# A change to a kernel

A Trainium2 kernel in raw Bass. Each change is traced through the code before it is run; then its result is given, and at the end why.

## The inputs

From the reference program:

~~~python
D_MODEL = 1024
BATCH = 1
SEQ = 256
DEPTH = 1
DEC_BATCH = 8
DEC_SEQ = 8
PAST_LEN = 2048
PAGE_SIZE = 128
DN_HEADS = 8
DN_DK = 128
DN_DV = 128
DN_CONV = 4
DN_CHUNK = 64
GM_WIDTH = 1024
GM_GROUPS = 8
GM_CHUNK = 128
N_EXPERTS = 32
TOP_K = 4
D_EXPERT = 1024
SWIGLU_LIMIT = 7.0
SWIGLU_ALPHA = 1.702
MOE_BLOCK = 128
PLE_DIM = 256
EPS = 1e-6
QK_W = DN_HEADS * DN_DK
V_W = DN_HEADS * DN_DV
QKV_W = 2 * QK_W + V_W
IN_SIZES = (QKV_W, DN_HEADS, DN_HEADS, V_W, GM_WIDTH, GM_WIDTH, D_MODEL, D_MODEL)
IN_COLS = sum(IN_SIZES)
kernel_name = 'hybrid_gdn_chunkmlp_moe_step'
~~~

The reference program's inputs, by name, type and shape:

~~~text
x_prompt: float32 [1, 256, 1024]
x_sample: float32 [8, 8, 1024]
state_delta: float32 [1, 8, 8, 128, 128]
state_conv: float32 [1, 8, 3, 3072]
p_prompt: float32 [1, 1, 256, 256]
p_sample: float32 [1, 8, 8, 256]
norm1_g: float32 [1, 1024]
w_in: float32 [1, 1024, 8208]
conv_w: float32 [1, 4, 3072]
a_log: float32 [1, 8]
dt_bias: float32 [1, 8]
dn_norm_g: float32 [1, 128]
w_proj_a: float32 [1, 1024, 1024]
gm_ln_g: float32 [1, 1024]
gm_ln_b: float32 [1, 1024]
gm_ws: float32 [1, 8, 128, 128]
gm_bs: float32 [1, 8, 128]
w_proj_b: float32 [1, 1024, 1024]
w_out: float32 [1, 1024, 1024]
norm2_g: float32 [1, 1024]
router_w: float32 [1, 1024, 32]
router_b: float32 [1, 32]
moe_w1: float32 [1, 32, 1024, 2048]
moe_b1: float32 [1, 32, 2048]
moe_w2: float32 [1, 32, 1024, 1024]
moe_b2: float32 [1, 32, 1024]
norm3_g: float32 [1, 1024]
ple_w: float32 [1, 256, 1024]
ple_gate_w: float32 [1, 1024, 1024]
final_norm_g: float32 [1024]
~~~

## The kernel

This version passes the check below. Parts that the changes do not touch are left out, as marked.

~~~python
from contextlib import ExitStack
import numpy as np
import concourse.bass as bass
from concourse import mybir
F32 = mybir.dt.float32
BF16 = mybir.dt.bfloat16
I32 = mybir.dt.int32
U32 = mybir.dt.uint32
ALU = mybir.AluOpType
ACT = mybir.ActivationFunctionType
AX = mybir.AxisListType
P = 128
D = 1024
KD = D // P
SEQ, DB, DS = 256, 8, 8
TOK = SEQ + DB * DS
TILES = ((0, 128), (128, 128), (256, 64))
H = 8
QKV = 3 * D
FT = QKV // P
TAPS = 4
G = 8
NE, TOPK = 32, 4
SLOTS = 64
MAXB = NE + TOK * TOPK // SLOTS
PLE = 256
EPS = 1e-6
LIMIT, ALPHA = 7.0, 1.702
COL_AB, COL_GATE, COL_U, COL_V, COL_MA, COL_MB = 3072, 3088, 4112, 5136, 6160, 7184
HB = 64
LEVELS = (7, 7, 3)
FAR = 16384.0
CONST = {}
# ... lines 34 to 58 left out
CONSTS = _constants()
NCONST = CONSTS.shape[1]
def hybrid_layer(nc, t):
    ctx = ExitStack()
    with ctx:
        sems = {}
        def sem(name):
            if name not in sems:
                sems[name] = ctx.enter_context(nc.semaphore(name))
            return sems[name]
        arena_words = 53000
        arena = ctx.enter_context(nc.sbuf_tensor("arena", [P, arena_words], F32))
        top = [0]
        def region(words):
            at = top[0]
            top[0] += words
            assert top[0] <= arena_words, top[0]
            return at
        def view(at, *dims):
            n = int(np.prod(dims))
            v = arena[:, at:at + n]
            if len(dims) == 1:
                return v
            names = "abcd"[:len(dims)]
            return v.rearrange(f"p ({' '.join(names)}) -> p {' '.join(names)}",
                               **{k: d for k, d in zip(names, dims)})
        UNIT = 4096
        slot_at = [region(UNIT) for _ in range(6)]
        FRONT_SLOTS = 2
        scratch = slot_at[4]
        cst_at = region(NCONST)
        x_at = region(3 * D)
        hT_at = region(KD * TOK)
        qkv_at = region(FT * TOK)
# ... lines 93 to 97 left out
        def cst(name, rows=P, cols=None):
            at, n = CONST[name]
            return arena[0:rows, cst_at + at:cst_at + at + (n if cols is None else cols)]
        ident = cst("ident")
# ... lines 102 to 112 left out
        ZW = 3 + SEQ + DB * (3 + DS)
        CW = ZW - 3
# ... lines 115 to 120 left out
        sc_rows = view(v_at, QKV)
# ... lines 122 to 124 left out
        def heads(at):
            return view(at, H, P)
        DBm, _, mT, X, XT, W, rT, r = [heads(scratch + i * 1024) for i in range(8)]
# ... lines 128 to 135 left out
        GR, S, S0x = [heads(big_at + i * 1024) for i in range(3)]
# ... lines 137 to 141 left out
        WT = view(scratch + 5120, G, P)
# ... lines 143 to 150 left out
        def small(*dims):
            n = int(np.prod(dims))
            v = view(sm[0], *dims) if len(dims) > 1 else arena[:, sm[0]:sm[0] + n]
            sm[0] += n
            assert sm[0] <= small_at + 1100
            return v
        wab = small(KD, 16)
        rows_in = small(P)
        colsT = small(P)
        ssq = small(3)
        rstd = small(3)
# ... lines 162 to 180 left out
        def moe(*dims):
            n = int(np.prod(dims))
            if mo[0] < big_at and mo[0] + n > v_at:
                mo[0] = big_at
            v = view(mo[0], *dims) if len(dims) > 1 else arena[:, mo[0]:mo[0] + n]
            mo[0] += n
            assert mo[0] <= small_at
            return v
        h2T = moe(KD, TOK)
        h2 = moe(3, D)
# ... lines 191 to 231 left out
        LAST_BANKS = (6, 0, 2)
        PLE_BANKS = (4, 5, 6, 7, 2)
        ple_moved = y_sb[0:64]
        assert mo[0] <= small_at, (mo[0], small_at)
        ps = ctx.enter_context(nc.psum_tensor("ps", [P, 8, 512], F32))
        pj = [ps[:, 0, :], ps[:, 1, :]]
        def pair(b, n=P):
            return ps[:, b:b + 2, :].rearrange("p a (h c) -> p (a h) c", c=P)[:, :, 0:n]
        G01, G23, G45 = (lambda n=P: pair(2, n)), (lambda n=P: pair(4, n)), (lambda n=P: pair(6, n))
        def blocks64(bank):
            return ps[:, bank, :].rearrange("p (h c) -> p h c", c=HB)
        def masks_before(tt):
            return sum(min(n, 6) for n in LEVELS[:tt])
# ... lines 245 to 251 left out
        NCH = len(chunk_src)
        C_GATE, C_U, C_V, C_MA, C_MB, C_PA, C_PB, C_WO = 6, 8, 10, 12, 14, 16, 18, 20
        landed = [sem(f"weights_landed{s}") for s in range(6)]
        used = [sem(f"weights_used{s}") for s in range(6)]
        N_QKV, N_AB, N_GATE, N_U, N_V, N_MA, N_MB, N_YA, N_YB, N_WO, N_END = (
# ... lines 257 to 262 left out
        def bank_wait(pe, n):
            if n >= 2:
                pe.wait_ge(bank_free[n % 2], n // 2)
        def evacuated(eng, n):
            eng.wait_ge(bank_free[n % 2], n // 2 + 1)
        def chunk_wait(eng, c):
            eng.wait_ge(landed[c % FRONT_SLOTS], 16 * (c // FRONT_SLOTS + 1))
        before = [len([c for c in range(NCH) if c % FRONT_SLOTS == s]) for s in range(6)]
        uslot = [(u + 2) % 6 for u in range(6)]
        class Chain:
            def __init__(self, eng, s):
                self.eng, self.s, self.n = eng, s, 0
            def __call__(self, ins):
                self.n += 1
                ins.then_inc(self.s, 1)
            def wait(self):
                self.eng.wait_ge(self.s, self.n)
            def link(self, ins):
                self(ins)
                self.wait()
        block = ctx.enter_context(nc.Block())
        @block.sync
        def _(sp):
            sp.dma_start(arena[:, cst_at:cst_at + NCONST], t["consts"]).then_inc(sem("consts_in"), 16)
            sp.dma_start(x[:, 0:2, :], t["x_prompt"][0].rearrange("(a p) d -> p a d", p=P)).then_inc(sem("x_in"), 16)
            sp.dma_start(x[0:64, 2, :], t["x_sample"].rearrange("b s d -> (b s) d")).then_inc(sem("x_in"), 16)
            sp.dma_start(rows_in[0:96, :], t["conv_w"][0].rearrange("t (f p) -> (t f) p", p=P)).then_inc(sem("rows_loaded"), 16)
            for i, name in enumerate(("norm1_g", "norm2_g", "norm3_g")):
                sp.dma_start(rows_in[96 + 8 * i:104 + 8 * i, :],
                             t[name][0].rearrange("(k p) -> k p", p=P)).then_inc(sem("rows_loaded"), 16)
            sp.dma_start(rows_in[120:121, :], t["dn_norm_g"]).then_inc(sem("rows_loaded"), 16)
            sp.dma_start(sc_rows[0:24, :], t["state_conv"][0].rearrange("b r n -> (b r) n")).then_inc(sem("rows_loaded"), 16)
            for c in range(FRONT_SLOTS):
                sp.dma_start(slots[c], chunk_src[c]).then_inc(landed[c], 16)
                if c == 0:
                    sp.dma_start(wab, w_in[:, :, COL_AB:COL_AB + 16]).then_inc(sem("ab_in"), 16)
                    sp.dma_start(alog, t["a_log"].broadcast_to([P, H])).then_inc(sem("ab_in"), 16)
                    sp.dma_start(dtb, t["dt_bias"].broadcast_to([P, H])).then_inc(sem("ab_in"), 16)
            def chunk(c):
                sp.wait_ge(proj_done, free_at[c - FRONT_SLOTS])
                sp.dma_start(slots[c % FRONT_SLOTS], chunk_src[c]).then_inc(landed[c % FRONT_SLOTS], 16)
# ... lines 304 to 312 left out
            sp.wait_ge(sem("S0_product"), 2 * H)
# ... lines 314 to 333 left out
            def unit_src(e, u):
                if u < 4:
                    return t["moe_w1"][0, e, u * 256:(u + 1) * 256, :].rearrange("(k p) n -> p k n", p=P)
                return t["moe_w2"][0, e, (u - 4) * 512:(u - 3) * 512, :].rearrange("(k p) n -> p k n", p=P)
            def unit_dst(u):
                return slots[uslot[u]].rearrange("p k n -> p (k n)").rearrange("p (k n) -> p k n", k=2 if u < 4 else 4)
# ... lines 340 to 344 left out
                    sp.wait_ge(sem("merged"), KD)
# ... lines 346 to 377 left out
        def _(pool):
# ... lines 379 to 381 left out
            def fill_old(n):
                if n >= 3:
                    pool.wait_ge(sem("conv_done"), n - 2)
                    pool.wait_ge(sem("last3_done"), 2 * (n - 2))
                pool.wait_ge(sem("old_turned"), n // 4 + 1)
                zs = zpad[n % 3][:, 3 + SEQ:].rearrange("p (b j) -> p b j", b=DB)
                pool.tensor_copy(zs[:, :, 0:3], oldT[:, n, :].rearrange("p (b j) -> p b j", b=DB)).then_inc(sem("old_filled"), 1)
            def keep_last(n):
                evacuated(pool, n)
                zs = zpad[n % 3][:, 3 + SEQ:].rearrange("p (b j) -> p b j", b=DB)
                pool.tensor_copy(last3[:, n, 0:3], zpad[n % 3][:, SEQ:SEQ + 3]).then_inc(sem("last3_done"), 1)
                pool.tensor_copy(last3[:, n, 3:27].rearrange("p (b j) -> p b j", b=DB), zs[:, :, DS:DS + 3]).then_inc(sem("last3_done"), 1)
# ... lines 394 to 404 left out
            def load_state(i):
                pool.dma_start(S0[i % 4], t["state_delta"][0, :, i % H].rearrange("b k v -> k b v")).then_inc(sem(f"S0_in{i % 4}"), 16)
# ... lines 407 to 437 left out
            for h in range(H):
                if h >= 4:
                    pool.wait_ge(sem(f"S0_stored{h % 4}"), 16)
                    load_state(8 + h)
                pool.wait_ge(sem("u_ready"), 3)
                if h >= 2:
                    pool.wait_ge(sem("S0_product"), 2 * (h - 1))
                pool.tensor_tensor([X, XT][h % 2][0:64], W[0:64, h, :].rearrange("p (a c) -> p a c", a=1).broadcast_to([64, DB, P]),
                                   cst("seq8", 64).rearrange("p (a c) -> p a c", c=1).broadcast_to([64, DB, P]),
                                   ALU.mult).then_inc(sem("uexp_ready"), 1)
            pool.wait_ge(sem("o_normed"), 3)
            pool.wait_ge(sem("S0_product"), 2 * H)
            pool.memset(wnat8[0:64], 0.0).then_inc(sem("wnat8_zero"), 1)
            pool.wait_ge(sem("router_in"), 16 * 4)
            for i in range(3):
                pool.wait_ge(sem(f"S0_stored{i}"), 32)
            part0, part1 = b12s[0:NE, :], b12c[0:NE, :]
            link = lambda ins, n: (ins.then_inc(sem("bias_chain"), 1), pool.wait_ge(sem("bias_chain"), n))
            link(pool.tensor_copy(part0, b12[0:NE, :]), 1)
            link(pool.tensor_tensor(b12[0:NE, :], b12[0:NE, :], part0, ALU.subtract), 2)
# ... lines 458 to 464 left out
        def _(pe):
            def mm(out, lhsT, rhs, first, last):
                return pe.matmul(out, lhsT, rhs, start=first, stop=last, skip_group_check=True)
            pe.wait_ge(sem("consts_in"), 16)
            pe.wait_ge(sem("rows_loaded"), 16 * 6)
            pe.transpose(ps[:, 0, 0:121], rows_in[0:121, :], ident[0:121, 0:121]).then_inc(sem("rows_turned"), 1)
            for g in range(6):
                for i in range(4):
                    f = 4 * g + i
                    m = pe.transpose(ps[:, 2 + g, 24 * i:24 * i + 24], sc_rows[0:24, f * P:(f + 1) * P], ident[0:24, 0:24])
                m.then_inc(sem("old_done"), 1)
            pe.wait_ge(sem("xn_ready"), 3)
            pe.wait_ge(sem("cols_ready"), 1)
            for k in range(KD):
                if k >= 2:
                    pe.wait_ge(sem("hT_ready"), k - 1)
                for tt, (t0, tn) in enumerate(TILES):
                    m = pe.transpose(pj[k % 2][:, t0:t0 + tn], x[0:tn, tt, k * P:(k + 1) * P], ident[0:tn, 0:tn])
                m.then_inc(sem("hT_done"), 1)
            def features(n, c, m, rhs):
                chunk_wait(pe, c)
                bank_wait(pe, n)
                for k in range(KD):
                    last = mm(pj[n % 2][:, 0:TOK], slots[c % FRONT_SLOTS][:, k, m * P:(m + 1) * P], rhs[:, k, :], k == 0, k == KD - 1)
                last.then_inc(proj_done, 1)
            def rows(n, c, tt, lhs):
                t0, tn = TILES[tt]
                chunk_wait(pe, c)
                bank_wait(pe, n)
                if tt == 2:
                    for k in range(KD):
                        for g in range(2):
                            last = mm(pj[n % 2][64 * g:64 * g + 64, 0:256], lhs[:, k, t0:t0 + tn],
                                      slots[c % FRONT_SLOTS][:, k, 256 * g:256 * g + 256], k == 0, k == KD - 1)
                    last.then_inc(proj_done, 1)
                    return
                for k in range(KD):
                    last = mm(pj[n % 2][0:tn, :], lhs[:, k, t0:t0 + tn], slots[c % FRONT_SLOTS][:, k, :], k == 0, k == KD - 1)
                last.then_inc(proj_done, 1)
# ... lines 504 to 526 left out
            filled = [N_GATE]
            def fill(count=1):
                for _ in range(count):
                    n = filled[0]
                    filled[0] += 1
                    if n < N_V:
                        features(n, C_GATE + (n - N_GATE) // 4, (n - N_GATE) % 4, hT)
                    elif n < N_MA:
                        rows(n, C_V + (n - N_V) // 3, (n - N_V) % 3, hT)
                    else:
                        features(n, C_MA + (n - N_MA) // 4, (n - N_MA) % 4, hT)
            pe.wait_ge(sem("newrows_ready"), 6)
            pe.wait_ge(sem("g_ready"), 3)
            for tt, (t0, tn) in enumerate(TILES):
                mm(ps[0:tn, 7, 16 * tt:16 * tt + 8], cst("tri8" if tt == 2 else "tri", tn, tn), gg[0:tn, tt, :], True, True)
                m = mm(ps[0:tn, 7, 16 * tt + 8:16 * tt + 16], cst("same8" if tt == 2 else "ones", tn, tn), gg[0:tn, tt, :], True, True)
            m.then_inc(sem("cum_done"), 1)
            fill(3)
            pe.wait_ge(sem("qk_normed"), 2)
            pe.wait_ge(sem("silu_done"), 2 * FT)
            for tt, (t0, tn) in enumerate(TILES):
# ... lines 548 to 639 left out
                pe.wait_ge(sem("u_ready"), tt + 1)
# ... lines 641 to 656 left out
                if tt < 2:
                    fill()
            for h in range(H):
                pe.wait_ge(sem("uexp_ready"), h + 1)
                if h >= 2:
                    pe.wait_ge(sem("S0_new"), h - 1)
                elif h == 1:
                    pe.wait_ge(sem("o_ready"), 3)
                for a in range(2):
                    mm(ps[:, [6, 4][h % 2] + a, :], kd[0:64, h, :], [X, XT][h % 2][0:64, 4 * a:4 * a + 4, :], True, True).then_inc(sem("S0_product"), 1)
                if h % 4 == 3:
                    fill()
# ... lines 669 to 694 left out
            pe.wait_ge(sem("merged"), KD)
# ... lines 696 to 698 left out
            pe.wait_ge(sem("xn_ready"), 6)
# ... lines 700 to 735 left out
            def select(value):
                pe.wait_ge(sem("psel_ready"), value)
                for tt, (t0, tn) in enumerate(TILES):
                    for g in range(2):
                        m = mm(ps[64 * g:64 * g + 64, 3, :], Psel[0:tn, tt, :], h2[0:tn, tt, 512 * g:512 * g + 512], tt == 0, tt == 2)
                m.then_inc(sem("sel_done"), 1)
            def turn_rows(value):
                pe.wait_ge(sem("xsel_ready"), value)
                for j in range(4):
                    m = pe.transpose(ps[:, 5, P * j:P * j + P], xsel[:, P * j:P * j + P], ident)
                m.then_inc(sem("xT_done"), 1)
            def combine(tt, y_value, free_value):
                t0, tn = TILES[tt]
                if tt == 0:
                    pe.wait_ge(sem("ysb_ready"), y_value)
                    pe.wait_ge(sem("pgT_ready"), y_value)
                pe.wait_ge(sem("comb_free"), free_value)
                for g in range(2):
                    m = mm(ps[:, 6 + g, :], PgT[64 * g:64 * g + 64, t0:t0 + P], y_sb[64 * g:64 * g + 64, :], True, True)
                m.then_inc(sem("comb_done"), 1)
# ... lines 756 to 762 left out
            with pe.Fori(0, nb) as b:
# ... lines 764 to 784 left out
                        m = mm(ps[64 * g:64 * g + 64, part, :], Ebc[0:96, :], b12s[0:96, c0:c0 + 512], False, True)
                m.then_inc(sem("hid_done"), 1)
                select(b + 2)
                turn_rows(b + 2)
                pe.wait_ge(sem("act_ready"), b + 1)
                for j in range(4):
                    m = pe.transpose(ps[:, 4, P * j:P * j + P], a_sb[:, P * j:P * j + P], ident)
                m.then_inc(sem("actT_done"), 1)
                pe.wait_ge(sem("actT_ready"), b + 1)
                for u in range(4, 6):
                    s = uslot[u]
                    w = slots[s].rearrange("p k n -> p (k n)").rearrange("p (k n) -> p k n", k=4)
# ... lines 797 to 810 left out
                m.then_inc(sem("pgT_done"), 1)
            pe.wait_ge(sem("ysb_ready"), nb + 1)
            pe.wait_ge(sem("pgT_ready"), nb + 1)
            for tt, (t0, tn) in enumerate(TILES):
                pe.wait_ge(sem(("comb_free", "hid_free", "xsel_ready")[tt]), (nb * 3 + 1, nb + 1, nb + 1)[tt])
# ... lines 816 to 827 left out
            def ple_products(n, bank, lhsT, weights, kn):
                tt = min(n // 2, 2)
                t0, tn = TILES[tt]
                for k in range(kn):
                    if tt < 2:
                        m = mm(ps[:, bank, :], lhsT[:, k, t0:t0 + tn], weights(k, n % 2), k == 0, k == kn - 1)
                    else:
                        for g in range(2):
                            m = mm(ps[64 * g:64 * g + 64, bank, :], lhsT[:, k, t0:t0 + tn], weights(k, g), k == 0, k == kn - 1)
                return m
            for n in range(5):
                if n == 2:
                    pe.wait_ge(sem("comb_free"), nb * 3 + 2)
                elif n == 4:
                    pe.wait_ge(sem("comb_free"), nb * 3 + 4)
                ple_products(n, PLE_BANKS[n], pT, lambda k, g: wp[:, k, 512 * g:512 * g + 512], 2).then_inc(sem("ple_done"), 1)
            pe.wait_ge(sem("xn_ready"), 9)
            for k in range(KD):
                if k >= 2:
# ... lines 847 to 851 left out
            for half in range(2):
                pe.wait_ge(landed[uslot[half]], 16 * (before[uslot[half]] + NE + 1))
            for n in range(5):
                if n >= 2:
                    pe.wait_ge(sem("ple_sig_ready"), n - 1)
                ple_products(n, n % 2, h3T, lambda k, g: slots[uslot[g]][:, k, :], KD).then_inc(sem("ple_done"), 1)
        @block.scalar
        def _(act):
            ch = Chain(act, sem("act_chain"))
            ACTF = nc.scalar.activation
            act.wait_ge(sem("x_in"), 32)
            act.wait_ge(sem("consts_in"), 16)
            act.wait_ge(sem("zeroed"), 4)
            for tt, (t0, tn) in enumerate(TILES):
                ch(ACTF(view(qkv_at + tt * D, D)[0:tn], x[0:tn, tt, :], ACT.Square, accum_out=ssq[0:tn, tt:tt + 1]))
            ch.wait()
            ACTF(rstd, ssq, ACT.Sqrt, bias=cst("eps"), scale=1.0 / D).then_inc(sem("rms_ready"), 1)
            act.wait_ge(sem("cols_ready"), 1)
            for k in range(KD):
                act.wait_ge(sem("hT_done"), k + 1)
                ACTF(hT[:, k, :], pj[k % 2][:, 0:TOK], ACT.Copy, scale=g1[:, k:k + 1]).then_inc(sem("hT_ready"), 1)
            def silu_part(n):
                act.wait_ge(sem("conv_done"), n + 1)
                if n >= 2:
                    act.wait_ge(sem("silu_done"), 2 * (n - 1))
                ACTF(sg[n % 2][:, 0:CW], cv[n % 2][:, 0:CW], ACT.Sigmoid).then_inc(sem("sig_done"), 1)
            act.wait_ge(sem("pool_zeroed"), 3)
            for n in range(FT):
# ... lines 880 to 884 left out
                ACTF(zs[:, :, 3:3 + DS], pj[n % 2][:, SEQ:TOK].rearrange("p (b j) -> p b j", b=DB), ACT.Copy)
                ACTF(zpad[n % 3][:, 3:3 + SEQ], pj[n % 2][:, 0:SEQ], ACT.Copy).then_inc(bank_free[n % 2], 1)
                if n:
                    silu_part(n - 1)
# ... lines 889 to 904 left out
            def keep(count=1):
                for _ in range(count):
                    n = left[0]
                    left[0] += 1
                    act.wait_ge(proj_done, n + 1)
                    if N_V <= n < N_MA:
                        half, tt = divmod(n - N_V, 3)
                        if n == N_V:
                            act.wait_ge(sem("qk_normed"), 2)
                        if tt < 2:
                            m = ACTF(vtok[:, tt, 512 * half:512 * half + 512], pj[n % 2], ACT.Copy)
                        else:
                            for g in range(2):
                                c0 = 512 * half + 256 * g
                                m = ACTF(vtok[0:64, 2, c0:c0 + 256], pj[n % 2][64 * g:64 * g + 64, 0:256], ACT.Copy)
                        m.then_inc(bank_free[n % 2], 1)
                    else:
                        dst = gateT if n < N_U else uT if n < N_V else maT if n < N_MB else mbT
                        i = (n - N_GATE) % 8 if n < N_V else (n - N_MA) % 8
                        ACTF(dst[:, i, :], pj[n % 2][:, 0:TOK], ACT.Copy).then_inc(bank_free[n % 2], 1)
# ... lines 925 to 930 left out
            for tt, (t0, tn) in enumerate(TILES):
# ... lines 932 to 959 left out
                if tt < 2:
                    act.wait_ge(sem("r_done"), tt + 1)
                    ACTF(r[0:tn], G45()[0:tn], ACT.Copy).then_inc(sem("r_ready"), 1)
                else:
                    keep()
                    for s, (_, sn) in enumerate(TILES):
                        ACTF(vtok[0:sn, s, :], vtok[0:sn, s, :], ACT.Gelu, accum_out=msum[0:sn, s:s + 1]).then_inc(sem("gelu_ready"), 1)
                    ACTF(uT, uT, ACT.Gelu).then_inc(sem("ugelu_ready"), 1)
                    keep()
                act.wait_ge(sem("u_done"), tt + 1)
                ACTF(W[0:tn], G01()[0:tn], ACT.Copy).then_inc(sem("u_ready"), 1)
                keep()
                act.wait_ge(sem("sumsq_done"), 2 * H + tt + 1)
                ACTF(rT[:, :, 0:tn], G01(tn), ACT.Ln, bias=cst("eps"), scale=1.0 / P).then_inc(sem("ln_done"), 1)
                act.wait_ge(sem("ln_done"), 2 * H + tt + 1)
                ACTF(rT[:, :, 0:tn], rT[:, :, 0:tn], ACT.Exp, scale=-0.5).then_inc(sem("rs_ready"), 1)
                if tt < 2:
                    keep()
            act.wait_ge(sem("o_normed"), 3)
            ACTF(sgm, gateT, ACT.Sigmoid).then_inc(sem("branch_sig_ready"), 1)
            keep(2)
            assert left[0] == N_YA
            for n in (N_YA - 1, N_YA - 2):
                evacuated(act, n)
            ACTF(maT, maT, ACT.Sigmoid).then_inc(sem("branch_sig_ready"), 1)
            ACTF(mbT, mbT, ACT.Sigmoid).then_inc(sem("branch_sig_ready"), 1)
            for tt, (t0, tn) in enumerate(TILES):
                act.wait_ge(sem("vc_ready"), tt + 1)
                ch.link(ACTF(view(scratch + 6656, D)[0:tn], vtok[0:tn, tt, :], ACT.Square, accum_out=mvar[0:tn, tt:tt + 1]))
            ACTF(mrs, mvar, ACT.Sqrt, bias=cst("eps"), scale=1.0 / D).then_inc(sem("ln_std_ready"), 1)
            def rms(ready):
                for tt, (t0, tn) in enumerate(TILES):
                    ready(tt)
                    ch(ACTF(h2[0:tn, tt, :], x[0:tn, tt, :], ACT.Square, accum_out=ssq[0:tn, tt:tt + 1]))
                ch.wait()
                ACTF(rstd, ssq, ACT.Sqrt, bias=cst("eps"), scale=1.0 / D).then_inc(sem("rms_ready"), 1)
            rms(lambda tt: evacuated(act, N_WO + 3 + tt))
            for k in range(KD):
                n = N_END + k
                act.wait_ge(sem("hT_done"), KD + k + 1)
                ACTF(h2T[:, k, :], pj[n % 2][:, 0:TOK], ACT.Copy, scale=g2[:, k:k + 1]).then_inc(bank_free[n % 2], 1)
            act.wait_ge(sem("top_ready"), 1)
            ACTF(gates[:, :, 0:TOPK], gates[:, :, 0:TOPK], ACT.Exp).then_inc(sem("gexp_ready"), 1)
            act.wait_ge(sem("tables_ready"), 1)
            nb = act.value_load(tab[0:1, 96 + NE - 1:96 + NE], min_val=1, max_val=MAXB)
            def rows_out(value):
                act.wait_ge(sem("sel_done"), value)
                ACTF(xsel, ps[:, 3, :], ACT.Copy).then_inc(sem("xsel_ready"), 1)
            rows_out(1)
            with act.Fori(0, nb) as b:
                act.wait_ge(sem("glu_gate_ready"), b + 1)
                ACTF(s_sb, g_sb, ACT.Sigmoid, scale=ALPHA).then_inc(sem("glu_sig_ready"), 1)
                rows_out(b + 2)
                act.wait_ge(sem("actT_done"), b + 1)
                ACTF(actT.rearrange("p j c -> p (j c)"), ps[:, 4, :], ACT.Copy).then_inc(sem("actT_ready"), 1)
                act.wait_ge(sem("y_done"), b + 1)
                ACTF(y_sb, ps[:, 2, :], ACT.Copy).then_inc(sem("ysb_ready"), 1)
                act.wait_ge(sem("pgT_done"), b + 2)
                ACTF(PgT[:, 0:TOK], ps[:, 4, 0:TOK], ACT.Copy).then_inc(sem("pgT_ready"), 1)
            act.wait_ge(sem("pT_done"), 1)
            for k in range(2):
                ACTF(pT[:, k, :], ps[:, 4 + k, 0:TOK], ACT.Copy).then_inc(sem("pT_ready"), 1)
            rms(lambda tt: act.wait_ge(sem("comb_free"), nb * 3 + 2 + tt))
            for k in range(KD):
                act.wait_ge(sem("hT_done"), 2 * KD + k + 1)
                ACTF(h3T[:, k, :], ps[:, k % 2, 0:TOK], ACT.Copy, scale=g3[:, k:k + 1]).then_inc(sem("hT_ready"), 1)
            for n in range(5):
                act.wait_ge(sem("ple_done"), 5 + n + 1)
                if n >= 2:
                    act.wait_ge(sem("ple_added"), n - 1)
                ACTF([g_sb, u_sb][n % 2], ps[:, n % 2, :], ACT.Sigmoid).then_inc(sem("ple_sig_ready"), 1)
                if n % 2 or n == 4:
                    tt = n // 2
                    tn = TILES[tt][1]
                    act.wait_ge(sem("ple_added"), n + 1)
                    ch.link(ACTF(h2[0:tn, tt, :], x[0:tn, tt, :], ACT.Square, accum_out=ssq[0:tn, tt:tt + 1]))
                    ACTF(rstd[0:tn, tt:tt + 1], ssq[0:tn, tt:tt + 1], ACT.Sqrt, bias=cst("eps", tn), scale=1.0 / D).then_inc(sem("rms_ready"), 1)
        @block.vector
        def _(dve):
            ch = Chain(dve, sem("dve_chain"))
            TT, TS, STT = dve.tensor_tensor, dve.tensor_scalar, dve.scalar_tensor_tensor
            def over_heads(ap, rows, n):
                return ap.rearrange("p (a c) -> p a c", a=1).broadcast_to([rows, H, n])
            dve.memset(ssq, 1.0).then_inc(sem("zeroed"), 1)
            dve.memset(mvar, 1.0).then_inc(sem("zeroed"), 1)
            dve.memset(msum, 0.0).then_inc(sem("zeroed"), 1)
            dve.memset(ab, 0.0).then_inc(sem("zeroed"), 1)
            dve.wait_ge(sem("rows_turned"), 1)
            dve.tensor_copy(colsT[:, 0:121], ps[:, 0, 0:121]).then_inc(sem("cols_ready"), 1)
            for g in range(6):
                dve.wait_ge(sem("old_done"), g + 1)
                dve.tensor_copy(oldT[:, 4 * g:4 * g + 4, :], ps[:, 2 + g, 0:96].rearrange("p (f j) -> p f j", f=4)).then_inc(sem("old_turned"), 1)
            def normalise(k, dst):
                dve.wait_ge(sem("rms_ready"), k)
                ch.link(dve.reciprocal(rstd, rstd))
                for tt, (t0, tn) in enumerate(TILES):
                    yield TS(dst[0:tn, tt, :], x[0:tn, tt, :], rstd[0:tn, tt:tt + 1], None, ALU.mult)
            for m in normalise(1, x):
                m.then_inc(sem("xn_ready"), 1)
            def samples(w):
                return w[:, 3 + SEQ:3 + SEQ + DB * (3 + DS)].rearrange("p (b j) -> p b j", b=DB)[:, :, 0:DS]
            def silu_mul(n):
                dve.wait_ge(sem("sig_done"), n + 1)
                TT(qkvT[:, n, 0:SEQ], cv[n % 2][:, 0:SEQ], sg[n % 2][:, 0:SEQ], ALU.mult).then_inc(sem("silu_done"), 1)
                TT(qkvT[:, n, SEQ:TOK].rearrange("p (b j) -> p b j", b=DB), samples(cv[n % 2]), samples(sg[n % 2]),
                   ALU.mult).then_inc(sem("silu_done"), 1)
            dve.wait_ge(sem("cols_ready"), 1)
            for n in range(FT):
                evacuated(dve, n)
# ... lines 1069 to 1080 left out
            dve.wait_ge(sem("zeroed"), 4)
# ... lines 1082 to 1086 left out
            def wide8(ap):
                return ap.rearrange("p (a c) -> p a c", a=1).broadcast_to([P, 3, 8])
# ... lines 1089 to 1103 left out
            dve.memset(gce, 0.0).then_inc(sem("zeroed"), 1)
            dve.wait_ge(sem("zeroed"), 5)
# ... lines 1106 to 1127 left out
                    dve.wait_ge(sem("act_chain"), 10)
# ... lines 1129 to 1205 left out
                dve.wait_ge(sem("S0_product"), 2 * h + 2)
# ... lines 1207 to 1219 left out
            def norm_v(tt):
                tn = TILES[tt][1]
                if tt == 0:
                    dve.wait_ge(sem("ln_std_ready"), 1)
                    ch.link(dve.reciprocal(mrs, mrs))
                    dve.wait_ge(sem("mlp_in"), 16 * 12)
                    dve.wait_ge(sem("vc_ready"), 3)
                ch.link(STT(vtok[0:tn, tt, :], vtok[0:tn, tt, :], mrs[0:tn, tt:tt + 1], lng[0:tn], ALU.mult, ALU.mult))
                TT(vtok[0:tn, tt, :], vtok[0:tn, tt, :], lnb[0:tn], ALU.add).then_inc(sem("vnorm_ready"), 1)
            def merge_a(i):
                n = N_YA + i
                dve.wait_ge(proj_done, n + 1)
                dve.wait_ge(sem("gated_ready"), 1)
                TT(mixT[:, i, :], maT[:, i, :], pj[n % 2][:, 0:TOK], ALU.mult).then_inc(bank_free[n % 2], 1)
# ... lines 1234 to 1263 left out
            for i in range(8):
# ... lines 1265 to 1269 left out
                if i >= 2:
                    dve.wait_ge(sem("merged"), i - 1)
                TT(tmp, mbT[:, i, :], pj[n % 2][:, 0:TOK], ALU.mult).then_inc(bank_free[n % 2], 1)
                evacuated(dve, n)
                TT(mixT[:, i, :], mixT[:, i, :], tmp, ALU.add).then_inc(sem("merged"), 1)
            dve.wait_ge(sem("x_in"), 64)
            dve.wait_ge(sem("vnorm_ready"), 3)
            for half in range(2):
                for tt, (t0, tn) in enumerate(TILES):
                    n = N_WO + 3 * half + tt
                    dve.wait_ge(proj_done, n + 1)
# ... lines 1281 to 1285 left out
                        ch.link(dve.tensor_copy(moved, pj[n % 2][64:128, 0:256]))
                        ch.link(TT(xb, xb, moved, ALU.add))
                        TT(xa, xa, pj[n % 2][0:64, 0:256], ALU.add).then_inc(bank_free[n % 2], 1)
            for n in (N_WO + 4, N_WO + 5):
                evacuated(dve, n)
            for m in normalise(2, h2):
                m.then_inc(sem("xn_ready"), 1)
            ch(dve.memset(logit[:, 2, :], 0.0))
            dve.wait_ge(sem("router_in"), 16 * 4)
            ex = cst("expert")
            dve.wait_ge(sem("logits_done"), 1)
            dve.tensor_copy(logitT[0:NE], ps[0:NE, 5, 0:TOK]).then_inc(sem("logitT_ready"), 1)
            dve.wait_ge(sem("logits_done"), 2)
            ch.wait()
            ch(TT(logit[0:64, 2, :], ps[0:64, 6, 2 * NE:3 * NE], rbias[0:64], ALU.add))
            ch.link(TT(logit[:, 0:2, :], ps[:, 6, 0:2 * NE].rearrange("p (t e) -> p t e", e=NE),
                       rbias.rearrange("p (a e) -> p a e", a=1).broadcast_to([P, 2, NE]), ALU.add))
            for tt in range(3):
                ch(dve.max(top8[:, tt, :], logit[:, tt, :]))
            ch.wait()
            TT(gates[:, :, 0:TOPK], top8[:, :, 0:TOPK], top8[:, :, 0:1].broadcast_to([P, 3, TOPK]), ALU.subtract).then_inc(sem("top_ready"), 1)
            for tt in range(3):
                ch(dve.max_index(idx8[:, tt, :].bitcast(U32), top8[:, tt, :], logit[:, tt, :]))
            ch.wait()
            ch.link(dve.tensor_copy(idxf, idx8.bitcast(U32)))
            def choices(ap):
                return ap.rearrange("p (t k e) -> p t k e", t=3, k=TOPK)
# ... lines 1313 to 1329 left out
            for tt, (t0, tn) in enumerate(TILES):
                R = slice(0, tn)
# ... lines 1332 to 1349 left out
            for tt, (t0, tn) in enumerate(TILES):
                R = slice(0, tn)
# ... lines 1352 to 1357 left out
            dve.nop().then_inc(sem("comb_free"), 1)
            nb = dve.value_load(tab[0:1, 96 + NE - 1:96 + NE], min_val=1, max_val=MAXB)
            def pick(b):
                for tt, (t0, tn) in enumerate(TILES):
                    m = TS(Psel[0:tn, tt, :], cst("slot", tn, SLOTS), posb[0:tn, tt, bass.ds(b, 1)] if not isinstance(b, int)
                           else posb[0:tn, tt, b:b + 1], None, ALU.is_equal)
                m.then_inc(sem("psel_ready"), 1)
            def rows_turned(value):
                dve.wait_ge(sem("xT_done"), value)
                TT(xselT.rearrange("p (g j) s -> p g j s", g=2), ps[:, 5, :].rearrange("p (j g s) -> p g j s", j=4, g=2),
                   g2.rearrange("p (g j a) -> p g j a", g=2, a=1).broadcast_to([P, 2, 4, SLOTS]), ALU.mult).then_inc(sem("xselT_ready"), 1)
# ... lines 1369 to 1372 left out
            with dve.Fori(0, nb) as b:
# ... lines 1374 to 1380 left out
                for tt, (t0, tn) in enumerate(TILES):
                    dve.wait_ge(sem("comb_done"), b * 3 + tt + 1)
                    dve.wait_ge(sem("comb_free"), b * 3 + 1)
                    TT(x[0:tn, tt, :], x[0:tn, tt, :], ps[0:tn, 6:8, :].rearrange("p a c -> p (a c)"), ALU.add).then_inc(sem("comb_free"), 1)
                dve.wait_ge(sem("hid_done"), b + 1)
                TS(g_sb, ps[:, 0, :], LIMIT, None, ALU.min).then_inc(sem("glu_gate_ready"), 1)
                TS(u_sb, ps[:, 1, :], LIMIT, -LIMIT, ALU.min, ALU.max).then_inc(sem("hid_free"), 1)
                dve.wait_ge(sem("hid_free"), b + 2)
                STT(u_sb, u_sb, 1.0, g_sb, ALU.add, ALU.mult).then_inc(sem("glu_up_ready"), 1)
# ... lines 1390 to 1393 left out
            for tt, (t0, tn) in enumerate(TILES):
                dve.wait_ge(sem("comb_done"), nb * 3 + tt + 1)
                dve.wait_ge(sem("comb_free"), nb * 3 + 1)
                b0 = LAST_BANKS[tt]
                TT(x[0:tn, tt, :], x[0:tn, tt, :], ps[0:tn, b0:b0 + 2, :].rearrange("p a c -> p (a c)"), ALU.add).then_inc(sem("comb_free"), 1)
            dve.wait_ge(sem("comb_free"), nb * 3 + 4)
            for m in normalise(3, h2):
                m.then_inc(sem("xn_ready"), 1)
            for n in range(5):
                tt = min(n // 2, 2)
                tn = TILES[tt][1]
# ... lines 1405 to 1414 left out
                    ch.link(TT(xa, xa, s_[0:64], ALU.add))
                    TT(xb, xb, ple_moved, ALU.add).then_inc(sem("ple_added"), 1)
                if n % 2 or n == 4:
                    dve.wait_ge(sem("rms_ready"), 4 + tt)
                    ch.link(dve.reciprocal(rstd[0:tn, tt:tt + 1], rstd[0:tn, tt:tt + 1]))
                    STT(x[0:tn, tt, :], x[0:tn, tt, :], rstd[0:tn, tt:tt + 1], fng[0:tn], ALU.mult, ALU.mult).then_inc(sem("y_ready"), 1)
INS = ("x_prompt", "x_sample", "state_delta", "state_conv", "p_prompt", "p_sample", "norm1_g", "w_in", "conv_w",
       "a_log", "dt_bias", "dn_norm_g", "w_proj_a", "gm_ln_g", "gm_ln_b", "gm_ws", "gm_bs", "w_proj_b", "w_out",
       "norm2_g", "router_w", "router_b", "moe_w1", "moe_b1", "moe_w2", "moe_b2", "norm3_g", "ple_w", "ple_gate_w",
       "final_norm_g")
OUTS = (("out_yp", (1, SEQ, D)), ("out_ys", (DB, DS, D)), ("out_sd_p", (1, 1, H, P, P)), ("out_sc_p", (1, 1, TAPS - 1, QKV)),
        ("out_sd_s", (1, DB, H, P, P)), ("out_sc_s", (1, DB, TAPS - 1, QKV)), ("out_gv", (1, DB, DS, D)))
def kernel(**inputs):
# ... lines 1428 to 1431 left out
    for name in INS:
        a = np.ascontiguousarray(inputs[name])
        arrays[f"in_{name}"] = a
        tensors[name] = nc.dram_tensor(f"in_{name}", a.shape, mybir.dt.from_np(a.dtype), kind="ExternalInput").ap()
    arrays["in_consts"] = CONSTS
    tensors["consts"] = nc.dram_tensor("in_consts", CONSTS.shape, F32, kind="ExternalInput").ap()
    for name, shape in OUTS:
        tensors[name] = nc.dram_tensor(name, shape, F32, kind="ExternalOutput").ap()
# ... lines 1440 to 1443 left out
~~~

## The check

Each version is built for the chip and then run in the instruction-level simulator with its race detector on. The run must end, and the outputs must be finite and agree with the reference within bounds. A version can fail by a data race, a semaphore race, a deadlock, NaN or inf, wrong values, a read of memory that it has not written, or a refusal by the build. The simulator fills memory that was never written with NaN and refuses most reads of bytes that still belong to an earlier tile.

## Change 1, to the kernel above

~~~diff
--- before.py
+++ after.py
@@ -283,9 +283,9 @@
         block = ctx.enter_context(nc.Block())
         @block.sync
         def _(sp):
-            sp.dma_start(arena[:, cst_at:cst_at + NCONST], t["consts"]).then_inc(sem("consts_in"), 16)
             sp.dma_start(x[:, 0:2, :], t["x_prompt"][0].rearrange("(a p) d -> p a d", p=P)).then_inc(sem("x_in"), 16)
             sp.dma_start(x[0:64, 2, :], t["x_sample"].rearrange("b s d -> (b s) d")).then_inc(sem("x_in"), 16)
+            sp.dma_start(arena[:, cst_at:cst_at + NCONST], t["consts"]).then_inc(sem("consts_in"), 16)
             sp.dma_start(rows_in[0:96, :], t["conv_w"][0].rearrange("t (f p) -> (t f) p", p=P)).then_inc(sem("rows_loaded"), 16)
             for i, name in enumerate(("norm1_g", "norm2_g", "norm3_g")):
                 sp.dma_start(rows_in[96 + 8 * i:104 + 8 * i, :],
@@ -439,10 +439,12 @@
                 if h >= 4:
                     pool.wait_ge(sem(f"S0_stored{h % 4}"), 16)
                     load_state(8 + h)
+                if h % 2:
+                    continue
                 pool.wait_ge(sem("u_ready"), 3)
                 if h >= 2:
                     pool.wait_ge(sem("S0_product"), 2 * (h - 1))
-                pool.tensor_tensor([X, XT][h % 2][0:64], W[0:64, h, :].rearrange("p (a c) -> p a c", a=1).broadcast_to([64, DB, P]),
+                pool.tensor_tensor(X[0:64], W[0:64, h, :].rearrange("p (a c) -> p a c", a=1).broadcast_to([64, DB, P]),
                                    cst("seq8", 64).rearrange("p (a c) -> p a c", c=1).broadcast_to([64, DB, P]),
                                    ALU.mult).then_inc(sem("uexp_ready"), 1)
             pool.wait_ge(sem("o_normed"), 3)
@@ -467,20 +469,20 @@
                 return pe.matmul(out, lhsT, rhs, start=first, stop=last, skip_group_check=True)
             pe.wait_ge(sem("consts_in"), 16)
             pe.wait_ge(sem("rows_loaded"), 16 * 6)
-            pe.transpose(ps[:, 0, 0:121], rows_in[0:121, :], ident[0:121, 0:121]).then_inc(sem("rows_turned"), 1)
-            for g in range(6):
-                for i in range(4):
-                    f = 4 * g + i
-                    m = pe.transpose(ps[:, 2 + g, 24 * i:24 * i + 24], sc_rows[0:24, f * P:(f + 1) * P], ident[0:24, 0:24])
-                m.then_inc(sem("old_done"), 1)
+            pe.transpose(ps[:, 2, 0:121], rows_in[0:121, :], ident[0:121, 0:121]).then_inc(sem("rows_turned"), 1)
             pe.wait_ge(sem("xn_ready"), 3)
-            pe.wait_ge(sem("cols_ready"), 1)
             for k in range(KD):
                 if k >= 2:
                     pe.wait_ge(sem("hT_ready"), k - 1)
                 for tt, (t0, tn) in enumerate(TILES):
                     m = pe.transpose(pj[k % 2][:, t0:t0 + tn], x[0:tn, tt, k * P:(k + 1) * P], ident[0:tn, 0:tn])
                 m.then_inc(sem("hT_done"), 1)
+            pe.wait_ge(sem("cols_ready"), 1)
+            for g in range(6):
+                for i in range(4):
+                    f = 4 * g + i
+                    m = pe.transpose(ps[:, 2 + g, 24 * i:24 * i + 24], sc_rows[0:24, f * P:(f + 1) * P], ident[0:24, 0:24])
+                m.then_inc(sem("old_done"), 1)
             def features(n, c, m, rhs):
                 chunk_wait(pe, c)
                 bank_wait(pe, n)
@@ -535,13 +537,14 @@
                         rows(n, C_V + (n - N_V) // 3, (n - N_V) % 3, hT)
                     else:
                         features(n, C_MA + (n - N_MA) // 4, (n - N_MA) % 4, hT)
+            fill(2)
             pe.wait_ge(sem("newrows_ready"), 6)
             pe.wait_ge(sem("g_ready"), 3)
             for tt, (t0, tn) in enumerate(TILES):
                 mm(ps[0:tn, 7, 16 * tt:16 * tt + 8], cst("tri8" if tt == 2 else "tri", tn, tn), gg[0:tn, tt, :], True, True)
                 m = mm(ps[0:tn, 7, 16 * tt + 8:16 * tt + 16], cst("same8" if tt == 2 else "ones", tn, tn), gg[0:tn, tt, :], True, True)
             m.then_inc(sem("cum_done"), 1)
-            fill(3)
+            fill()
             pe.wait_ge(sem("qk_normed"), 2)
             pe.wait_ge(sem("silu_done"), 2 * FT)
             for tt, (t0, tn) in enumerate(TILES):
@@ -657,7 +660,7 @@
                 if tt < 2:
                     fill()
             for h in range(H):
-                pe.wait_ge(sem("uexp_ready"), h + 1)
+                pe.wait_ge(sem(("uexp_ready", "uexp_odd_ready")[h % 2]), h // 2 + 1)
                 if h >= 2:
                     pe.wait_ge(sem("S0_new"), h - 1)
                 elif h == 1:
@@ -785,11 +788,11 @@
                         m = mm(ps[64 * g:64 * g + 64, part, :], Ebc[0:96, :], b12s[0:96, c0:c0 + 512], False, True)
                 m.then_inc(sem("hid_done"), 1)
                 select(b + 2)
-                turn_rows(b + 2)
                 pe.wait_ge(sem("act_ready"), b + 1)
                 for j in range(4):
                     m = pe.transpose(ps[:, 4, P * j:P * j + P], a_sb[:, P * j:P * j + P], ident)
                 m.then_inc(sem("actT_done"), 1)
+                turn_rows(b + 2)
                 pe.wait_ge(sem("actT_ready"), b + 1)
                 for u in range(4, 6):
                     s = uslot[u]
@@ -859,13 +862,15 @@
         def _(act):
             ch = Chain(act, sem("act_chain"))
             ACTF = nc.scalar.activation
+            def rms(tt, squares):
+                tn = TILES[tt][1]
+                ch.link(ACTF(squares[0:tn], x[0:tn, tt, :], ACT.Square, accum_out=ssq[0:tn, tt:tt + 1]))
+                ACTF(rstd[0:tn, tt:tt + 1], ssq[0:tn, tt:tt + 1], ACT.Sqrt, bias=cst("eps", tn), scale=1.0 / D).then_inc(sem("rms_ready"), 1)
             act.wait_ge(sem("x_in"), 32)
             act.wait_ge(sem("consts_in"), 16)
             act.wait_ge(sem("zeroed"), 4)
-            for tt, (t0, tn) in enumerate(TILES):
-                ch(ACTF(view(qkv_at + tt * D, D)[0:tn], x[0:tn, tt, :], ACT.Square, accum_out=ssq[0:tn, tt:tt + 1]))
-            ch.wait()
-            ACTF(rstd, ssq, ACT.Sqrt, bias=cst("eps"), scale=1.0 / D).then_inc(sem("rms_ready"), 1)
+            for tt in range(3):
+                rms(tt, view(qkv_at + tt * D, D))
             act.wait_ge(sem("cols_ready"), 1)
             for k in range(KD):
                 act.wait_ge(sem("hT_done"), k + 1)
@@ -975,9 +980,21 @@
                 ACTF(rT[:, :, 0:tn], rT[:, :, 0:tn], ACT.Exp, scale=-0.5).then_inc(sem("rs_ready"), 1)
                 if tt < 2:
                     keep()
+            def spread_u(h):
+                if h >= 3:
+                    act.wait_ge(sem("S0_product"), 2 * (h - 1))
+                for b in range(DB):
+                    m = ACTF(XT[0:64, b, :], W[0:64, h, :], ACT.Copy, scale=cst("seq8", 64)[:, b:b + 1])
+                m.then_inc(sem("uexp_odd_ready"), 1)
+            act.wait_ge(sem("u_ready"), 3)
+            spread_u(1)
             act.wait_ge(sem("o_normed"), 3)
             ACTF(sgm, gateT, ACT.Sigmoid).then_inc(sem("branch_sig_ready"), 1)
-            keep(2)
+            spread_u(3)
+            keep()
+            spread_u(5)
+            spread_u(7)
+            keep()
             assert left[0] == N_YA
             for n in (N_YA - 1, N_YA - 2):
                 evacuated(act, n)
@@ -987,13 +1004,9 @@
                 act.wait_ge(sem("vc_ready"), tt + 1)
                 ch.link(ACTF(view(scratch + 6656, D)[0:tn], vtok[0:tn, tt, :], ACT.Square, accum_out=mvar[0:tn, tt:tt + 1]))
             ACTF(mrs, mvar, ACT.Sqrt, bias=cst("eps"), scale=1.0 / D).then_inc(sem("ln_std_ready"), 1)
-            def rms(ready):
-                for tt, (t0, tn) in enumerate(TILES):
-                    ready(tt)
-                    ch(ACTF(h2[0:tn, tt, :], x[0:tn, tt, :], ACT.Square, accum_out=ssq[0:tn, tt:tt + 1]))
-                ch.wait()
-                ACTF(rstd, ssq, ACT.Sqrt, bias=cst("eps"), scale=1.0 / D).then_inc(sem("rms_ready"), 1)
-            rms(lambda tt: evacuated(act, N_WO + 3 + tt))
+            for tt in range(3):
+                evacuated(act, N_WO + 3 + tt)
+                rms(tt, h2[:, tt, :])
             for k in range(KD):
                 n = N_END + k
                 act.wait_ge(sem("hT_done"), KD + k + 1)
@@ -1019,7 +1032,9 @@
             act.wait_ge(sem("pT_done"), 1)
             for k in range(2):
                 ACTF(pT[:, k, :], ps[:, 4 + k, 0:TOK], ACT.Copy).then_inc(sem("pT_ready"), 1)
-            rms(lambda tt: act.wait_ge(sem("comb_free"), nb * 3 + 2 + tt))
+            for tt in range(3):
+                act.wait_ge(sem("comb_free"), nb * 3 + 2 + tt)
+                rms(tt, h2[:, tt, :])
             for k in range(KD):
                 act.wait_ge(sem("hT_done"), 2 * KD + k + 1)
                 ACTF(h3T[:, k, :], ps[:, k % 2, 0:TOK], ACT.Copy, scale=g3[:, k:k + 1]).then_inc(sem("hT_ready"), 1)
@@ -1030,10 +1045,8 @@
                 ACTF([g_sb, u_sb][n % 2], ps[:, n % 2, :], ACT.Sigmoid).then_inc(sem("ple_sig_ready"), 1)
                 if n % 2 or n == 4:
                     tt = n // 2
-                    tn = TILES[tt][1]
                     act.wait_ge(sem("ple_added"), n + 1)
-                    ch.link(ACTF(h2[0:tn, tt, :], x[0:tn, tt, :], ACT.Square, accum_out=ssq[0:tn, tt:tt + 1]))
-                    ACTF(rstd[0:tn, tt:tt + 1], ssq[0:tn, tt:tt + 1], ACT.Sqrt, bias=cst("eps", tn), scale=1.0 / D).then_inc(sem("rms_ready"), 1)
+                    rms(tt, h2[:, tt, :])
         @block.vector
         def _(dve):
             ch = Chain(dve, sem("dve_chain"))
@@ -1044,18 +1057,18 @@
             dve.memset(mvar, 1.0).then_inc(sem("zeroed"), 1)
             dve.memset(msum, 0.0).then_inc(sem("zeroed"), 1)
             dve.memset(ab, 0.0).then_inc(sem("zeroed"), 1)
+            def normalise(k, tt, dst):
+                tn = TILES[tt][1]
+                dve.wait_ge(sem("rms_ready"), 3 * (k - 1) + tt + 1)
+                ch.link(dve.reciprocal(rstd[0:tn, tt:tt + 1], rstd[0:tn, tt:tt + 1]))
+                TS(dst[0:tn, tt, :], x[0:tn, tt, :], rstd[0:tn, tt:tt + 1], None, ALU.mult).then_inc(sem("xn_ready"), 1)
+            for tt in range(3):
+                normalise(1, tt, x)
             dve.wait_ge(sem("rows_turned"), 1)
-            dve.tensor_copy(colsT[:, 0:121], ps[:, 0, 0:121]).then_inc(sem("cols_ready"), 1)
+            dve.tensor_copy(colsT[:, 0:121], ps[:, 2, 0:121]).then_inc(sem("cols_ready"), 1)
             for g in range(6):
                 dve.wait_ge(sem("old_done"), g + 1)
                 dve.tensor_copy(oldT[:, 4 * g:4 * g + 4, :], ps[:, 2 + g, 0:96].rearrange("p (f j) -> p f j", f=4)).then_inc(sem("old_turned"), 1)
-            def normalise(k, dst):
-                dve.wait_ge(sem("rms_ready"), k)
-                ch.link(dve.reciprocal(rstd, rstd))
-                for tt, (t0, tn) in enumerate(TILES):
-                    yield TS(dst[0:tn, tt, :], x[0:tn, tt, :], rstd[0:tn, tt:tt + 1], None, ALU.mult)
-            for m in normalise(1, x):
-                m.then_inc(sem("xn_ready"), 1)
             def samples(w):
                 return w[:, 3 + SEQ:3 + SEQ + DB * (3 + DS)].rearrange("p (b j) -> p b j", b=DB)[:, :, 0:DS]
             def silu_mul(n):
@@ -1274,6 +1287,7 @@
                 TT(mixT[:, i, :], mixT[:, i, :], tmp, ALU.add).then_inc(sem("merged"), 1)
             dve.wait_ge(sem("x_in"), 64)
             dve.wait_ge(sem("vnorm_ready"), 3)
+            dve.wait_ge(sem("merged"), KD)
             for half in range(2):
                 for tt, (t0, tn) in enumerate(TILES):
                     n = N_WO + 3 * half + tt
@@ -1286,10 +1300,9 @@
                         ch.link(dve.tensor_copy(moved, pj[n % 2][64:128, 0:256]))
                         ch.link(TT(xb, xb, moved, ALU.add))
                         TT(xa, xa, pj[n % 2][0:64, 0:256], ALU.add).then_inc(bank_free[n % 2], 1)
-            for n in (N_WO + 4, N_WO + 5):
-                evacuated(dve, n)
-            for m in normalise(2, h2):
-                m.then_inc(sem("xn_ready"), 1)
+                    if half and tt:
+                        normalise(2, tt - 1, h2)
+            normalise(2, 2, h2)
             ch(dve.memset(logit[:, 2, :], 0.0))
             dve.wait_ge(sem("router_in"), 16 * 4)
             ex = cst("expert")
@@ -1396,9 +1409,8 @@
                 dve.wait_ge(sem("comb_free"), nb * 3 + 1)
                 b0 = LAST_BANKS[tt]
                 TT(x[0:tn, tt, :], x[0:tn, tt, :], ps[0:tn, b0:b0 + 2, :].rearrange("p a c -> p (a c)"), ALU.add).then_inc(sem("comb_free"), 1)
-            dve.wait_ge(sem("comb_free"), nb * 3 + 4)
-            for m in normalise(3, h2):
-                m.then_inc(sem("xn_ready"), 1)
+            for tt in range(3):
+                normalise(3, tt, h2)
             for n in range(5):
                 tt = min(n // 2, 2)
                 tn = TILES[tt][1]
@@ -1415,7 +1427,7 @@
                     ch.link(TT(xa, xa, s_[0:64], ALU.add))
                     TT(xb, xb, ple_moved, ALU.add).then_inc(sem("ple_added"), 1)
                 if n % 2 or n == 4:
-                    dve.wait_ge(sem("rms_ready"), 4 + tt)
+                    dve.wait_ge(sem("rms_ready"), 10 + tt)
                     ch.link(dve.reciprocal(rstd[0:tn, tt:tt + 1], rstd[0:tn, tt:tt + 1]))
                     STT(x[0:tn, tt, :], x[0:tn, tt, :], rstd[0:tn, tt:tt + 1], fng[0:tn], ALU.mult, ALU.mult).then_inc(sem("y_ready"), 1)
 INS = ("x_prompt", "x_sample", "state_delta", "state_conv", "p_prompt", "p_sample", "norm1_g", "w_in", "conv_w",
~~~

### Trace

**Step 1. Inventory, in diff order.**
- sync: the `consts` DMA moves behind the two `x_in` DMAs.
- pool head loop: odd heads `continue` after `load_state`; even heads write X and raise `uexp_ready`.
- PE start: the row transpose goes to bank 2; the hT loop (banks 0, 1) precedes the `cols_ready` wait and the old-state transposes (banks 2 to 7).
- PE: `fill(2)` moves ahead of the `newrows_ready` and `g_ready` waits; one fill stays behind.
- PE head loop: waits alternate between `uexp_ready` and `uexp_odd_ready`, at h//2+1.
- PE expert loop: `turn_rows(b + 2)` (bank 5) moves behind the a_sb transposes (bank 4).
- ACT: `rms(tt, squares)` per tile, with three `rms_ready` per norm; `spread_u` writes XT.
- DVE: `normalise(k, tt, dst)` per tile; colsT is read from bank 2; one `merged` wait is added; the final wait is 10+tt.

**Step 2. DMA order.** ACT and PE still wait `consts_in` at 16, and ACT waits `x_in` at 32, the sum of both loads. This closes at once.

**Step 3. Can the start cycle?** PE turns rows, then waits `xn_ready` 3. DVE runs `normalise(1, 0..2)`, which needs `rms_ready` 1, 2, 3. ACT supplies these after `x_in`, `consts_in` and `zeroed`. DVE then waits `rows_turned`, already raised, and raises `cols_ready`. PE at k=0,1 waits nothing further; k=2 needs `hT_ready` 1, which ACT gives after `cols_ready` and `hT_done` 1. k=7 needs 6. There is no cycle.

**Step 4. Bank 2 twice.** The row transpose is read by `tensor_copy(colsT[:, 0:121], ps[:, 2, 0:121])`. PE passes `cols_ready` before old group 0 rewrites bank 2. Banks 0 and 1 have no earlier occupant when hT starts.

**Step 5. Lost implication.** Formerly `xn_ready` 3 also meant that all old copies had left banks 2 to 7; it no longer does. The printed next writer of these banks is the `cum` group in bank 7, after `newrows_ready` and `g_ready`. Between them stand at least 24 projections in banks 0 and 1. Pool's `fill_old(n)` waits `old_turned` n//4+1, and DVE finishes its six copies before its first convolution. The intervening PE lines are left out. On the printed lines `g_ready` 3 also appears to come from DVE work after the copies. No fault is shown.

**Step 6. Does the early `fill(2)` stall?** Each fill waits for its chunk and for bank n-2. Two fills need only projections preceding N_GATE to be evacuated; the third, which would need the first fill evacuated, stays behind `cum_done`. Numbers and order are unchanged, so `proj_done` and `free_at` hold. Whether ACT may now write gateT before `g_ready` the printed lines do not show. The placement of gateT is left out, so aliasing with convolution buffers cannot be decided here.

**Step 7. rms counts.** `ch.link` once per tile gives three `act_chain` increments, as before, so DVE's wait for `act_chain` 10 keeps its meaning. `rms_ready` reaches 3, 6, 9, then 10, 11, 12. `normalise(k, tt)` waits 3(k-1)+tt+1: 1..3, 4..6, 7..9. The final wait is 10, 11, 12. These match.

**Step 8. rstd and ssq bytes.** Sqrt writes `rstd[0:tn, tt]`, and reciprocal and TS read exactly that range. For tt=2 rows 64 to 127 are neither written nor read. In the first norm DVE overwrites x tile tt only after ACT's linked Square of that tile; ACT reads another tile meanwhile. Rewriting rstd in the next norm follows `xn_ready`, the PE transposes and `hT_done`.

**Step 9. Second norm, half=1.** At tt=0 DVE adds and raises bank_free for N_WO+3. At tt=1 it handles N_WO+4, then `normalise(2, 0, h2)` waits `rms_ready` 4; ACT needs only `evacuated(act, N_WO + 3)`. At tt=2 it handles N_WO+5, then waits 5; the last call waits 6. ACT's evacuation waits carry the removed DVE waits for N_WO+4 and +5. Could `moved` overwrite normalised h2? ACT already squared into h2 tiles 0 and 1 unordered with that `moved` write in the passing version, where an overlap would have been a race. PE's `xn_ready` 6 comes after the last evacuation, so rewriting pj is safe.

**Step 10. Third norm.** ACT waits `comb_free` nb*3+2+tt before each Square. The tile wait for `rms_ready` 7+tt therefore covers the dropped nb*3+4 wait for that tile. `xn_ready` 9 follows all three final adds, so banks 0 and 1 are free.

**Step 11. spread_u operands.** XT[0:64, b, :] and W[0:64, h, :] are both [64,128] in SBUF. The scale is a [64,1] pointer, which the Trainium skill's ScalarE page allows. Seq8 has eight columns by its old broadcast to [64, DB, P]. The increment sits on the last of eight ACTIVATEs, and the skill states that ScalarE's queue is strict FIFO.

**Step 12. spread_u ordering.** W's writer raises `u_ready` 3, and ACT waits for it. The wait for reuse is 2(h-1): h=3 waits 4 (heads 0, 1), h=5 waits 8, h=7 waits 12. Each covers head h-2. Pool's even heads: h=2 waits 2, h=6 waits 10. PE consumes counts 1 to 4 on each semaphore. The sync wait for `S0_product` 16 before scratch is reused still covers ACT's read of W, as PE h=7 needs `uexp_odd_ready` 4.

**Step 13. Can ACT block the heads?** ACT does spread 1, waits `o_normed` 3, spreads 3, keeps one (PE's fill after h=3), spreads 5 and 7, keeps one (after h=7). Each keep comes after the spreads its fill needs. The danger is `o_normed` 3 depending on DVE's S0 loop. Those DVE lines are left out. Pool waits for `o_normed` and `S0_product` 2H separately, which fits `o_normed` preceding the loop, and ACT's rs work for tile 2 ends before spread 1. No printed cycle exists.

**Step 14. turn_rows moved.** The old `xsel_ready` wait also protected bank 4 from ACT's previous PgT copy. Now `act_ready` b+1 does so: the activation product needs `glu_sig_ready` b+1, which ACT raises after that copy in its FIFO. The next `select` still follows `xsel_ready` b+2, so bank 3 is safe. DVE must produce `act_ready` before waiting for `xT_done` b+2; those four lines are left out.

**Step 15. Weighing.** No fault follows from printed lines. The riskiest new access is ACT writing XT, closed by `act.wait_ge(sem("S0_product"), 2 * (h - 1))`. Remaining risk lies in the unseen DVE order (steps 13, 14) and gateT's placement. The forecast is a pass.

Verdict before the run: it passes the check (chance of passing: 73 in 100).

### Result

The version passed the check.

## Why change 1 passed

A near version failed with a data race:

~~~text
RaceCondition: Single-core race (core 0)
WRITE(arena) without proper synchronization with prior op WRITE(arena) which is DVE instruction #1, but this WRITE is only synchronized with DVE instructions through #0.
Prior Instruction I-3631 : DVE Memset out=[dt.float32@arena_set+50991:[[53000, 128], [1, 3]]] mode=Const constant=1065353216  update:S[zeroed]++1
Current Instruction I-3004 : ACT Activation wait:S[consts_in]>=16 out=[dt.float32@arena_set+31663:[[53000, 128], [1, 1024]], dt.float32@arena_set+50991:[[53000, 128], [1, 1]]] in=[dt.float32@arena_set+26031:[[53000, 128], [1, 1024]], 0, 1, 0] func=ActivationFunctionType.Square  update:S[act_chain]++1
~~~

From that version to this one:

~~~diff
--- before.py
+++ after.py
@@ -869,4 +869,5 @@
             act.wait_ge(sem("x_in"), 32)
             act.wait_ge(sem("consts_in"), 16)
+            act.wait_ge(sem("zeroed"), 4)
             for tt in range(3):
                 rms(tt, view(qkv_at + tt * D, D))
~~~

The place that could most easily break is the first norm. DVE opens with `dve.memset(ssq, 1.0)`, and ACT then writes the same bytes through `accum_out=ssq[0:tn, tt:tt + 1]`. Neither `x_in` nor `consts_in` orders the two, because both count DMAs that the sync engine issued without waiting for any DVE work. Only `act.wait_ge(sem("zeroed"), 4)` does: the memsets of `ssq`, `mvar`, `msum` and `ab` raise it to 4. The fifth increment, from `gce`, comes later in DVE's stream.

The near version lacks exactly that line. Its message pairs I-3631, a DVE Memset at 50991 of width 3 with the bits of 1.0, with I-3004, an ACT Square whose second output is one column at 50991. That is tile 0's `ssq` column. The ACT write was synchronized with DVE only through #0, while the memset is #1. The rule comes from the message, and the skill's overview agrees: engines run in parallel and only semaphores order them.

With the wait absent, a late memset could put 1.0 over a sum before the Sqrt reads it (not run). With the wait present, the three `rms` calls write after the memset, and the `rms_ready` waits 1, 2 and 3 order DVE behind ACT.

On a chip. No chip run of this version is shown, and a pass in the simulator leaves that open.

The trace in hindsight. Step 3 named `zeroed` among ACT's waits but only asked about a cycle. Step 8 checked `rstd` and `ssq` and never set the `ssq` memset against the Square, so the pair in the near version's message was not examined.

Step 3 is false in "already raised": `rows_turned` needs `rows_loaded` at 96, which nothing orders before `rms_ready` or `xn_ready`. DVE may wait there, harmlessly.

Step 14 took from left-out DVE lines that the product behind `act_ready` waits for `glu_sig_ready`. Steps 5, 6 and 13 also leaned on left-out lines.

The pass settles, for the simulator, the doubts about banks 2 to 7, `gateT`, `o_normed` and the moved `turn_rows`. The counts in steps 7, 9, 10 and 12 hold on recount.

To carry over. When a statistics step is rewritten per tile, check that the engine writing the accumulator still waits for the other engine's initial memset of those bytes, since waits on DMA semaphores do not order it where the DMAs' issuer had not waited for that memset.
